# A change to a kernel

A Trainium2 kernel in raw Bass. Each change is traced through the code before it is run; then its result is given, and at the end why.

## The inputs

From the reference program:

~~~python
D_MODEL = 2048
BATCH = 1
SEQ = 256
DEPTH = 1
N_MIXERS = 2
N_HEADS = 16
HEAD_DIM = 128
N_KV_GROUPS = 4
HEADS_PER_GROUP = N_HEADS // N_KV_GROUPS
CMP_BLOCK = 32
CMP_STRIDE = 16
CMP_HIDDEN = 2 * HEAD_DIM
SEL_BLOCK = 64
SEL_TOPK = 16
WINDOW = 512
Q_BLOCK = 128
N_GATES = 3
KV_WIDTH = N_KV_GROUPS * HEAD_DIM
NSA_IN_COLS = N_HEADS * HEAD_DIM + 6 * KV_WIDTH + N_GATES * N_HEADS
REL_BUCKETS = 32
REL_MAX_DIST = 128
SSM_GROUP = 16
SSM_GROUPS = D_MODEL // SSM_GROUP
SSM_STATE = 64
D_FF = ((8 * D_MODEL + 2) // 3 + 255) // 256 * 256
N_NSA_LAYERS = (DEPTH + N_MIXERS - 1) // N_MIXERS
N_S5_LAYERS = DEPTH // N_MIXERS
RMS_EPS = 1e-6
NEG_INF = -1e30
FORCE_SCORE = 1e9
CHUNK = 64
MLSTM_HEADS = 8
MLSTM_WIDTH = D_MODEL
MLSTM_HEAD_DIM = MLSTM_WIDTH // MLSTM_HEADS
QK_CONV_WIDTH = 4
POOL_GROUPS = 4
POOL_WIDTH = D_MODEL // 2
POOL_GROUP_DIM = POOL_WIDTH // POOL_GROUPS
POOL_WINDOWS = (2, 4, 8, 16)
_drawn_inputs = setup_inputs
def setup_inputs(seed=0):
    out = dict(first_inputs(seed))
    for name, value in second_inputs(seed + 1).items():
        if name != "x":
            out[name + "_2"] = value
    return out
def setup_inputs(seed=0):
    import zlib
    import numpy as np
    out = dict(_drawn_inputs(seed))
    spreads = {}
    factors = {'mix_norm_g': 3.259,
     'cmp_pos_k': 7.917,
     'mlstm_i_bias_2': 64.0,
     'qk_conv_b_2': 8.0,
     'mlstm_norm_w_2': 3.088,
     'ffn_norm_g': 4.253,
     'cmp_pos_v': 2.715}
    for name, (base, spread) in spreads.items():
        noise = np.random.default_rng([zlib.crc32(name.encode()), seed]).standard_normal(out[name].shape)
        drawn = base * np.exp(spread * noise) if base else spread * noise
        out[name] = jnp.asarray(drawn.astype(out[name].dtype))
    for name, factor in factors.items():
        out[name] = (out[name] * factor).astype(out[name].dtype)
    return out
~~~

## The kernel

This version passes the check below. Parts that the changes do not touch are left out, as marked.

~~~python
import math
from contextlib import ExitStack, contextmanager
import numpy as np
import concourse.bass as bass
from concourse import mybir
F32 = mybir.dt.float32
F32R = mybir.dt.float32r
ACT = mybir.ActivationFunctionType
ALU = mybir.AluOpType
P = 128
S = 256
D = 2048
TT = S // P
KT = D // P
# ... lines 15 to 25 left out
EPS = 1e-6
NEG = -1e30
BLK, FT = 512, 4
HB, HT = BLK // 2, FT // 2
CC = 1024
NB = KT // 2
ND = FKT // 2
RING = 4
# ... lines 34 to 36 left out
NMG = 3 * NB + NB // 2
# ... lines 38 to 41 left out
C_OUT = C_Q + 4 * NB
# ... lines 43 to 45 left out
C_MG = C_ML + 1 + 4 * NML
C_WO = C_MG + 4 * NMG
CHUNKS = C_WO + 4 * NB
NARROW = (C_G1, C_ML + NB)
B_KV, B_G1, B_VC, B_Q = 0, 8, 9, 13
B_OUT = B_Q + 2 * GROUPS
B_UP = B_OUT + 6
B_DOWN = B_UP + 4 * NUP
B_ML = B_DOWN + 8
B_MG = B_ML + 1 + 4 * 12
B_WO = B_MG + 4 * 8
NO_CROSS_Q, NO_CROSS_UP, NO_CROSS_ML = 2, 8, 16
LOW = 64
TRI = P + S
KC = 16
K1 = KC + S
O_SEL, O_CMP, O_WIN = 0, TRI, TRI + 32
PCOLS = O_WIN + TRI
# ... lines 64 to 70 stand in the diff
def real(gi, n):
    return n < HPG and (not isinstance(gi, int) or gi * HPG + n >= 0)
class Pos:
    def __init__(self, base, i=0, n=0):
        if isinstance(i, int):
            base, i, n = base + i * n, 0, 0
        assert n % RING == 0
        self.base, self.i, self.n = base, i, n
    def at(self, j):
        return self.base + j if self.n == 0 else self.i * self.n + (self.base + j)
    def slot(self, j):
        return (self.base + j) % RING
    def lap(self, j):
        lap = (self.base + j) // RING
        return lap if self.n == 0 else self.i * (self.n // RING) + lap
    def exists(self, j):
        return self.n != 0 or self.base + j < CHUNKS
    def after_first_lap(self, j):
        return self.n != 0 or self.base + j >= RING
class Chain:
    def __init__(self, engine, done):
        self.engine, self.done, self.start, self.k, self.i, self.per = engine, done, 0, 0, 0, 0
    def link(self, instruction):
        self.k += 1
        instruction.then_inc(self.done, 1)
        base = self.start + self.k
        self.engine.wait_ge(self.done, base if isinstance(self.i, int) else self.i * self.per + base)
# ... lines 98 to 106 left out
def program(nc, d):
    ctx = ExitStack()
    def sb(name, shape, dt=F32, scope=ctx):
        return scope.enter_context(nc.sbuf_tensor(name, shape, dt))
    def sem(name):
        return ctx.enter_context(nc.semaphore(name))
    raw = [sb(f"raw{n}", [P, CC]) for n in range(RING)]
    w_hl = [sb(f"w_hl{n}", [P, 2, CC], F32R) for n in range(RING)]
    x_hl = sb("x_hl", [P, KT, 2, S], F32R)
# ... lines 116 to 127 stand in the diff
        v_sw = sb("v_sw", [P, 2, TT, GROUPS * DH], scope=s1)
        bias = sb("bias", [P, HEADS, S + TT * NC], scope=s1)
        gate = sb("gate", [P, HEADS, 3, TT], scope=s1)
        g_sig = sb("g_sig", [3 * HEADS, S], scope=s1)
        q_t = sb("q_t", [P, HPG, S], scope=s1)
# ... lines 133 to 163 left out
    with ExitStack() as s3:
# ... lines 165 to 167 left out
        with ExitStack() as s3a:
# ... lines 169 to 186 left out
            dec = sq[:, 0:3, :].rearrange("p a b -> p (a b)").rearrange("p (n c) -> p n c", n=2)
            hn = cq[:, :, 3:S + 3]
        with ExitStack() as s3b:
            m_hl = sb("m_hl", [P, KT, 2, S], F32R, scope=s3b)
            m_a = sb("m_a", [P, FT, S], scope=s3b)
# ... lines 192 to 199 stand in the diff
    g_row = vm[0:MH, 1, P:P + S]
    sets = [ctx.enter_context(nc.psum_tensor(f"set{n}", [P, 2 * BLK], F32)) for n in range(2)]
    m_01 = ctx.enter_context(nc.psum_tensor("misc01", [P, 2 * BLK], F32))
    m = [m_01[:, 0:BLK], m_01[:, BLK:2 * BLK]] + [ctx.enter_context(nc.psum_tensor(f"misc{n}", [P, BLK], F32)) for n in (2, 3)]
    u_dram = nc.dram_tensor("u_dram", [HEADS, 2 * S], F32, kind="Internal").ap()
    raw_ready = [sem(f"raw_ready{n}") for n in range(RING)]
    hi_ready, lo_ready = sem("hi_ready"), sem("lo_ready")
    chunks_done = sem("chunks_done")
    taken = sem("taken")
    crossed = sem("crossed")
    x_in = [sem(f"x_in{n}") for n in range(4)]
    hi_half = sem("hi_half")
    gains_in, rel_in, small_in = sem("gains_in"), sem("rel_in"), sem("small_in")
    consts, ones_ready = sem("consts"), sem("ones_ready")
    dve_own, act_own, pool_own = sem("dve_own"), sem("act_own"), sem("pool_own")
    xh_ready, x_ready = sem("xh_ready"), sem("x_ready")
    sq_ready, stats_ready, stats_sum = sem("sq_ready"), sem("stats_ready"), sem("stats_sum")
    var_ready, rms_ready = sem("var_ready"), sem("rms_ready")
    rel_done, u_ready, u_out, bias_in = sem("rel_done"), sem("u_ready"), sem("u_out"), sem("bias_in")
    gates_sig, gates_done, gates_ready = sem("gates_sig"), sem("gates_done"), sem("gates_ready")
    blk_in_ready, blk_h_ready, blk_ready = sem("blk_in_ready"), sem("blk_h_ready"), sem("blk_ready")
    hid_ready, hid_done, hid_copied, kvc_sum, kvc_ready = sem("hid_ready"), sem("hid_done"), sem("hid_copied"), sem("kvc_sum"), sem("kvc_ready")
    vg_ready, bg_in = sem("vg_ready"), sem("bg_in")
    scores_done, masked, exps_done = sem("scores_done"), sem("masked"), sem("exps_done")
    share_ready, probs_ready = sem("share_ready"), sem("probs_ready")
    pt_done, pt_ready, o_done, o_ready = sem("pt_done"), sem("pt_ready"), sem("o_done"), sem("o_ready")
    up_sig, up_prod, fh_ready, f_ready = sem("up_sig"), sem("up_prod"), sem("fh_ready"), sem("f_ready")
    cur_in, cur_free, decay_in = sem("cur_in"), sem("cur_free"), sem("decay_in")
    first_normed, gates_normed = sem("first_normed"), sem("gates_normed")
    z_sig, pool_done, pool_ready, mix_done = sem("z_sig"), sem("pool_done"), sem("pool_ready"), sem("mix_done")
    yb_made, ybh_ready, yb_ready = sem("yb_made"), sem("ybh_ready"), sem("yb_ready")
    conv_ready, conv_sig, qkv_ready = sem("conv_ready"), sem("conv_sig"), sem("qkv_ready")
    gt_done, g2_pre, g2_log, g2_f, f_done, g_ready, g_row_done, g_row_ready, g_bc_done, decay_arg, decay_ready = (
        sem("gt_done"), sem("g2_pre"), sem("g2_log"), sem("g2_f"), sem("f_done"), sem("g_ready"), sem("g_row_done"),
        sem("g_row_ready"), sem("g_bc_done"), sem("decay_arg"), sem("decay_ready"))
    ms_done, mp_ready, mpt_done, mpt_ready = sem("ms_done"), sem("mp_ready"), sem("mpt_done"), sem("mpt_ready")
    mh_sum = sem("mh_sum")
    mh_done, mh_ready, mh_sq, mn_done = sem("mh_done"), sem("mh_ready"), sem("mh_sq"), sem("mn_done")
    dec_ready = sem("dec_ready")
    mn_var, mn_root, o_sig, zg_sig = sem("mn_var"), sem("mn_root"), sem("o_sig"), sem("zg_sig")
# ... lines 240 to 247 stand in the diff
        both = sets[unit % 2][:, :].rearrange("p (f m s) -> p f m s", f=HT, m=2)
        return both[:, :, 0, :], both[:, :, 1, :]
    def row(n):
        return rms[:, n, 0:S]
    def rows(n, count=FT):
        return row(n).unsqueeze(1).to_broadcast([P, count, S])
    def col(n, t):
        return rms[:, n, S + t:S + t + 1]
    def flat(ap):
        return ap.rearrange("p a b -> p (a b)")
    def parts(at, j):
        w, whole = w_hl[at.slot(j)], raw[at.slot(j)][:, :]
        if at.n == 0 and at.at(j) in NARROW:
            both = w[:, :, :].rearrange("p a c -> p (a c)").rearrange("p (k a c) -> p k a c", k=KT, a=2)
# ... lines 262 to 267 stand in the diff
        unit = B_ML + 1 + 2 * b
        return Pos(C_ML + 1 + b * NB, i, NML), (unit + 12 * i if isinstance(i, int) else i * 12 + unit)
    def ml_set(i, b):
        return (B_ML + (0 if isinstance(i, int) and i == 0 and b == 0 else 1)) % 2
    @block.sync
    def _(sp):
        def load(c, slot):
            sp.dma_start(raw[slot][:, :], d["weights"][c]).then_inc(raw_ready[slot], 16)
        def load_x(n):
            sp.dma_start(h[:, 4 * n:4 * n + 4, :], d["x"][:, 4 * n:4 * n + 4, :]).then_inc(x_in[n], 16)
# ... lines 278 to 284 left out
        for n in range(RING):
            sp.wait_ge(lo_ready, n + 1)
# ... lines 287 to 289 left out
        with sp.Fori(2, CHUNKS // RING) as i:
            for n in range(RING):
                sp.wait_ge(lo_ready, i * RING + (n - RING + 1))
                load(i * RING + n, n)
# ... lines 294 to 303 stand in the diff
        g = nc.gpsimd
        for dst, name in ((rel[0:BUCKETS, :], "rel"), (ohd[:, :], "ohd")):
            pool.dma_start(dst, d[name]).then_inc(rel_in, 16)
        own.link(g.memset(rel[BUCKETS:BUCKETS + 1, :], 1.0))
        own.link(g.memset(ident[:, :], 0.0))
        g.affine_select(out=ident[:, :], in_=ident[:, :], compare_op=ALU.not_equal, fill=1.0, base=0,
                        pattern=[[-1, P]], channel_multiplier=1).then_inc(consts, 1)
        pool.wait_ge(chunks_done, 2)
# ... lines 312 to 323 left out
        def load_bias(gi):
            pool.dma_start(bias_g[:, :, :], bias[:, bass.ds(gi * HPG, HPG), :]).then_inc(bg_in, 16)
# ... lines 326 to 347 left out
        with pool.Fori(1, GROUPS - 1) as gi:
            group(gi)
        group(GROUPS - 1, last_group=True)
        pool.wait_ge(chunks_done, C_ML)
        for dst, name in ((sel, "sel"), (causal, "causal"), (tri, "tri"), (g_bias[:, :], "g_bias")):
            pool.dma_start(dst, d[name]).then_inc(decay_in, 16)
        pool.dma_start(cur[:, :], d["cur"][0]).then_inc(cur_in, 16)
        pool.wait_ge(decay_ready, MH // 2)
        g.tensor_copy(dec[:, :, :], decay[:, 0:2, :]).then_inc(dec_ready, 1)
        with pool.Fori(1, 4) as i:
# ... lines 358 to 368 stand in the diff
        a = nc.scalar.activation
        def split(at, j):
            if not at.exists(j):
                return
            act.wait_ge(raw_ready[at.slot(j)], (at.lap(j) + 1) * 16)
            if at.after_first_lap(j):
                act.wait_ge(chunks_done, at.at(j) - (RING - 1))
            high, _, whole = parts(at, j)
            a(high, whole, ACT.Copy).then_inc(hi_ready, 1)
        def take_cross(done, unit, src, dst):
            act.wait_ge(chunks_done, done)
            if not isinstance(unit, int) or unit > 0:
                act.wait_ge(taken, unit)
            a(dst, src, ACT.Copy).then_inc(crossed, 1)
        def splits(at, count, extras=None, unit=None, the_set=0):
            for j in range(count):
                split(at, j + AHEAD)
                if unit is not None and j == count // 2:
                    take_cross(at.at(j), unit, sums(the_set)[1], cross[:, :, :])
                if extras and j in extras:
                    extras[j]()
            if unit is not None:
                take_cross(at.at(count), unit + 1, sums(the_set + 1)[1], cross[:, :, :])
        def operand(kt, n):
            gain = gain2[:, kt] if n is None else gains[:, n, kt]
            a(x_hl[:, kt, 0, :], h[:, kt, :], ACT.Copy, scale=gain).then_inc(xh_ready, 1)
        def root(n, count):
            act.wait_ge(var_ready, count)
            a(rms[:, n, :], rtmp[:, :], ACT.Sqrt).then_inc(rms_ready, 1)
        def square(dst, src, free, scale=1.0):
            if free is not None:
                act.wait_ge(stats_ready, free)
            return a(dst, src, ACT.Square, scale=scale)
        act.dma_start(gains[:, :, :], d["gains"]).then_inc(gains_in, 16)
# ... lines 403 to 414 left out
        a(w_hl[0][:, 0, 0:BLK], raw[0][:, 0:BLK], ACT.Copy).then_inc(hi_half, 1)
        operand(bass.ds(2, 1), MIX)
        operand(bass.ds(3, 1), MIX)
        a(w_hl[0][:, 0, BLK:], raw[0][:, BLK:], ACT.Copy).then_inc(hi_ready, 1)
# ... lines 419 to 421 left out
        def square_x(n):
            square(x_sq[n], h[:, 4 * n:4 * n + 4, :], None).then_inc(sq_ready, 1)
# ... lines 424 to 428 left out
        for n in range(2):
            def blk_high(n=n):
                act.wait_ge(blk_in_ready, 2 * n + 2)
                a(blk_hl[:, n, :, 0:GROUPS * NC], blk_in[:, :, :, :].rearrange("p l g c -> p l (g c)"),
                  ACT.Copy).then_inc(blk_h_ready, 1)
# ... lines 434 to 446 left out
        def exps(gi, n):
            act.wait_ge(masked, gi * HPG + (n + 1))
            pr = prob[n % 2]
            for b, t, lo, w in ((1, 0, O_SEL, P), (1, 1, O_SEL + P, S), (0, 0, O_CMP, NC),
                                (0, 1, O_CMP + 16, NC), (2, 0, O_WIN, P), (2, 1, O_WIN + P, S)):
                last = a(pr[:, lo:lo + w], pr[:, lo:lo + w], ACT.Exp, bias=ntop[:, b, t:t + 1],
                         accum_out=total[n % 2][:, b, t:t + 1])
# ... lines 454 to 489 left out
        def up(i, first):
# ... lines 491 to 495 left out
            a(f_hl[:, bass.ds(i * FT, FT), 0, :], f_b[:, :, :], ACT.Copy).then_inc(fh_ready, 1)
# ... lines 497 to 499 left out
        for i in range(2):
            for b in range(2):
# ... lines 502 to 506 left out
                square(sq[:, :, :], h[:, bass.ds(i * (2 * FT) + b * FT, FT), :], free).then_inc(sq_ready, 1)
# ... lines 508 to 510 left out
                last.then_inc(sq_ready, 1)
# ... lines 512 to 514 left out
        def ya_high(i):
            act.wait_ge(ya_made, i + 1)
            a(ya_hl[:, bass.ds(i * FT, FT), 0, :], hn, ACT.Copy).then_inc(yah_ready, 1)
        def mlstm(i, first):
# ... lines 519 to 533 left out
            def yb_high():
                act.wait_ge(yb_made, i + 1)
                a(yb_hl[:, bass.ds(i * 2, 2), 0, :], t2[:, 2:4, :], ACT.Copy).then_inc(ybh_ready, 1)
# ... lines 537 to 539 left out
            def decays(pair):
                act.wait_ge(decay_arg, 1)
                for k in (2 * pair, 2 * pair + 1):
                    for t in range(TT):
                        part = decay[:, k, t * P:(t + 1) * P + t * P]
# ... lines 545 to 553 left out
            def take_pmt(n):
                act.wait_ge(mpt_done, i * 2 + (n + 1))
                a(pm_t[:, :], m[1][:, 0:TRI], ACT.Copy).then_inc(mpt_ready, 1)
            def square_heads(n):
                act.wait_ge(mh_ready, i * 2 + (n + 1))
                a(t2[:, 2 * n:2 * n + 2, :], hn[:, 2 * n:2 * n + 2, :], ACT.Square).then_inc(mh_sq, 1)
            def head_root(n):
                act.wait_ge(mn_var, i * 2 + (n + 1))
                a(stat[:, n, :], stat[:, n, :], ACT.Sqrt).then_inc(mn_root, 1)
# ... lines 563 to 568 left out
        with act.Fori(1, 4) as i:
            mlstm(i, False)
        def merge(i, extras=None):
# ... lines 572 to 576 left out
            a(m_b[:, :, :], m_b[:, :, :], ACT.Sigmoid).then_inc(gb_sig, 1)
            splits(Pos(C_MG + 2 * NB, i, NMG), NB, None, i * 8 + (B_MG + 4), B_MG)
            splits(Pos(C_MG + 3 * NB, i, NMG), NB // 2, None, i * 8 + (B_MG + 6), B_MG)
            act.wait_ge(mg_made, i + 1)
            a(m_hl[:, bass.ds(i * FT, FT), 0, :], m_t[:, :, :], ACT.Copy).then_inc(mh2_ready, 1)
# ... lines 582 to 604 stand in the diff
        v = nc.vector
        tt, stt = v.tensor_tensor, v.scalar_tensor_tensor
        def split(at, j):
            if not at.exists(j):
                return
            dve.wait_ge(hi_ready, at.at(j) + 1)
            high, low, whole = parts(at, j)
            tt(low, whole, high.bitcast(F32), ALU.subtract).then_inc(lo_ready, 1)
        def splits(at, count, extras=None, urgent=None, half=None):
            for j in range(count):
                if urgent and j in urgent:
                    urgent[j]()
                split(at, j + AHEAD)
                if half and j == count // 2:
                    dve.wait_ge(chunks_done, at.at(count // 2))
                    half()
                if extras and j in extras:
                    extras[j]()
            dve.wait_ge(chunks_done, at.at(count))
        def psum(number):
            return sets[number % 2][:, :].rearrange("p (f s) -> p f s", f=FT)
        def summed(dst, unit, the_set, no_cross):
            dve.wait_ge(crossed, unit + (1 - no_cross))
            return tt(dst, sums(the_set)[0], cross[:, :, :], ALU.add)
        def halves(dst):
            return [dst[:, h * HT:(h + 1) * HT, :] for h in range(2)]
        def operand(kt, n, count):
            gain = gain2[:, kt] if n is None else gains[:, n, kt]
            dve.wait_ge(xh_ready, count)
            stt(x_hl[:, kt, 1, :], h[:, kt, :], gain, x_hl[:, kt, 0, :].bitcast(F32),
                ALU.mult, ALU.subtract).then_inc(x_ready, 1)
        def variance(count, bank=0, width=S + TT):
            dve.wait_ge(stats_sum, count)
            own.link(v.tensor_scalar(rtmp[:, 0:width], m[bank][:, 0:width], 1.0 / D, EPS, ALU.mult, ALU.add))
            v.reciprocal(rtmp[:, 0:width], rtmp[:, 0:width]).then_inc(var_ready, 1)
        v.memset(ones[:, :], 1.0).then_inc(ones_ready, 1)
# ... lines 641 to 650 left out
        tt(w_hl[0][:, 1, BLK:], raw[0][:, BLK:], w_hl[0][:, 0, BLK:].bitcast(F32), ALU.subtract).then_inc(lo_ready, 1)
# ... lines 652 to 655 left out
        def add_x_squares(dst, src, count):
            dve.wait_ge(sq_ready, count)
            own.link(tt(x_sq[dst], x_sq[dst], x_sq[src], ALU.add))
        def add_squares(src, k, count, first):
            dve.wait_ge(sq_ready, count)
            own.link(tt(src[:, 0:2, :], src[:, 0:2, :], src[:, 2:4, :], ALU.add))
            if first:
                last = tt(stat[:, k, :], src[:, 0, :], src[:, 1, :], ALU.add)
            else:
                own.link(tt(src[:, 0, :], src[:, 0, :], src[:, 1, :], ALU.add))
                last = tt(stat[:, k, :], stat[:, k, :], src[:, 0, :], ALU.add)
            last.then_inc(stats_ready, 1)
        def take(unit, the_set, no_cross, dst, norm, scale=None):
            own.link(summed(dst, unit, the_set, no_cross))
            if scale is None:
                tt(dst, dst, rows(norm, HT), ALU.mult).then_inc(taken, 1)
            else:
                stt(dst, dst, scale, rows(norm, HT), ALU.mult, ALU.mult).then_inc(taken, 1)
        def take_block(at, unit, the_set, no_cross, dst, norm, scale=None, free=None, **steps):
# ... lines 675 to 681 left out
        def take_tokens(number, dsts, norm, width=BLK):
# ... lines 683 to 689 left out
        def first_half():
            dve.wait_ge(u_out, 16)
            summed(kv_c[:, 0, 0:HT, :], B_KV, B_KV, 0).then_inc(taken, 1)
# ... lines 693 to 695 left out
        def low_sums():
            dve.wait_ge(chunks_done, NB - 1)
# ... lines 698 to 712 left out
        for n in range(2):
# ... lines 714 to 726 left out
            def take_keys(half, n=n):
                unit = B_KV + 4 + 2 * n + half
# ... lines 729 to 800 left out
        def take_head(gi, n):
            head = gi * HPG + n
            dve.wait_ge(o_done, head + 1)
            halves = "p (t s) -> p t s"
# ... lines 805 to 832 left out
        def out_block(n):
            kts = bass.ds(n * FT, FT)
# ... lines 835 to 842 left out
        for n, extras in ((2, {0: lambda: out_block(1), 1: lambda: out_operands(1, B_OUT + 2), 2: h_squares(0), 5: h_squares(1)}),
                          (3, {1: lambda: out_operands(2, B_OUT + 4), 5: h_squares(2)})):
            unit = B_OUT + 2 * n - 2
            splits(Pos(C_OUT + n * NB), NB, extras,
                   half=lambda n=n, unit=unit: add_to_h(unit, bass.ds(n * FT, HT)))
            add_to_h(unit + 1, bass.ds(n * FT + HT, HT))
        out_operands(3, B_OUT + 6)
        def up(i, first):
# ... lines 851 to 866 left out
            kts = bass.ds(i * FT, FT)
# ... lines 868 to 873 left out
        for j in range(4):
            unit = B_DOWN + 2 * j
            splits(Pos(C_DOWN + j * ND), ND, final_squares(j - 1) if j else None,
                   half=lambda unit=unit, j=j: add_to_h(unit, bass.ds(j * FT, HT)))
# ... lines 878 to 893 left out
        def ya_low(i):
            dve.wait_ge(yah_ready, i + 1)
            kts = bass.ds(i * FT, FT)
            tt(ya_hl[:, kts, 1, :], hn, ya_hl[:, kts, 0, :].bitcast(F32), ALU.subtract).then_inc(ya_ready, 1)
        def mlstm(i, first):
# ... lines 899 to 917 left out
            else:
# ... lines 919 to 921 left out
                splits(at, NB, {0: lambda: zg_times_z(i - 1), 1: lambda: zg_times_sigmoid(i - 1), 3: lambda: ya_low(i - 1)},
                       half=take_u)
# ... lines 924 to 945 left out
            def arguments(pair):
                dve.wait_ge(g_bc_done, pair + 1)
                for k in (2 * pair, 2 * pair + 1):
                    src = m[pair][:, (k % 2) * S:(k % 2) * S + S]
                    for t in range(TT):
                        part = slice(t * P, (t + 1) * P + t * P)
# ... lines 952 to 971 left out
            def yb_low():
                dve.wait_ge(ybh_ready, i + 1)
                kts = bass.ds(i * 2, 2)
# ... lines 975 to 1019 left out
            def head_probs(n):
# ... lines 1021 to 1025 left out
                for t in range(TT):
                    part = slice(t * P, (t + 1) * P + t * P)
# ... lines 1028 to 1033 left out
                for t in range(TT):
                    part = slice(t * P, (t + 1) * P + t * P)
# ... lines 1036 to 1040 left out
            def head_sum(n):
                dve.wait_ge(mh_sq, i * 2 + (n + 1))
                tt(t2[:, 2 * n, :], t2[:, 2 * n, :], t2[:, 2 * n + 1, :], ALU.add).then_inc(mh_sum, 1)
            def head_var(n):
                dve.wait_ge(mn_done, i * 2 + (n + 1))
                own.link(v.tensor_scalar(stat[:, n, :], m[3][:, 0:S], 1.0 / MD, EPS, ALU.mult, ALU.add))
                v.reciprocal(stat[:, n, :], stat[:, n, :]).then_inc(mn_var, 1)
# ... lines 1048 to 1065 left out
            splits(ml_block(i, 5)[0], NB,
                   {0: lambda: head_sum(0), 2: lambda: head_out(1), 3: lambda: head_var(0), 4: lambda: head_sum(1),
                    5: lambda: head_norm(0), 6: lambda: head_var(1), 7: together(lambda: head_norm(1), gate_out)},
                   half=lambda: take_z(0))
# ... lines 1070 to 1074 left out
        def merge(i, extras=None):
# ... lines 1076 to 1084 left out
            splits(Pos(C_MG + 2 * NB, i, NMG), NB, half=lambda: first_gated(B_MG + 4, m_a, ga_sig))
            gated(B_MG + 4, m_a, 1)
            splits(Pos(C_MG + 3 * NB, i, NMG), NB // 2, half=lambda: first_gated(B_MG + 6, m_b, gb_sig))
            gated(B_MG + 6, m_b, 1)
            dve.wait_ge(taken, i * 8 + (B_MG + 8))
            tt(m_t[:, :, :], m_a[:, :, :], m_b[:, :, :], ALU.add).then_inc(mg_made, 1)
            dve.wait_ge(mh2_ready, i + 1)
            kts = bass.ds(i * FT, FT)
            tt(m_hl[:, kts, 1, :], m_t[:, :, :], m_hl[:, kts, 0, :].bitcast(F32), ALU.subtract).then_inc(m_ready, 1)
# ... lines 1094 to 1117 stand in the diff
        def await_set(number):
            if isinstance(number, int):
                if number > 1:
                    pe.wait_ge(taken, number - 1)
            else:
                pe.wait_ge(taken, number - 1)
        def block_features(at, j, out, hl, kts, first):
            pe.wait_ge(lo_ready, at.at(j) + 1)
            w = w_hl[at.slot(j)]
            for k, kt in enumerate(kts):
                for f in range(FT):
                    c = slice(k * BLK + f * P, k * BLK + (f + 1) * P)
                    o = out[:, f * S:(f + 1) * S]
                    starts = first and k == 0 and f % 2 == 0
                    mm(o, w[:, 0, c], hl[:, kt, 0, :], start=starts, stop=False, skip_group_check=True)
                    mm(o, w[:, 0, c], hl[:, kt, 1, :], start=False, stop=False, skip_group_check=True)
                    last = mm(o, w[:, 1, c], hl[:, kt, 0, :], start=False, stop=True, skip_group_check=True)
            return last
        def block_tokens(at, j, out, hl, kts, first):
            pe.wait_ge(lo_ready, at.at(j) + 1)
            w = w_hl[at.slot(j)]
            for k, kt in enumerate(kts):
                for t in range(TT):
                    o = out[:, t * BLK:(t + 1) * BLK]
                    c = slice(k * BLK, (k + 1) * BLK)
                    x = slice(t * P, (t + 1) * P)
# ... lines 1144 to 1149 stand in the diff
            tiles = [(k, kt, f) for k, kt in enumerate(kts) for f in range(HT)]
            def high():
                for k, kt, f in tiles:
                    c = slice(k * HB + f * P, k * HB + (f + 1) * P)
                    last = mm(out[:, f * 2 * S:(f + 1) * 2 * S], w[:, 0, c], hl[:, kt, :, :], start=first and k == 0, stop=low_first,
                              skip_group_check=True)
                return last
            def low():
                pe.wait_ge(lo_ready, at.at(j) + 1)
                for k, kt, f in tiles:
                    c = slice(k * HB + f * P, k * HB + (f + 1) * P)
                    last = mm(out[:, f * 2 * S + S:(f + 1) * 2 * S], w[:, 1, c], hl[:, kt, 0, :], start=False,
                              stop=not low_first, skip_group_check=True)
# ... lines 1163 to 1168 left out
        def unit_tokens(at, j, out, hl, kts, first, low_first):
            w = w_hl[at.slot(j)]
            tiles = [(k, kt, t) for k, kt in enumerate(kts) for t in range(TT)]
            pe.wait_ge(lo_ready, at.at(j) + 1)
# ... lines 1173 to 1187 left out
        def chunk(at, j, wait, emit):
            pe.wait_ge(hi_ready, at.at(j) + 1)
            if wait:
                pe.wait_ge(*wait)
            emit().then_inc(chunks_done, 1)
        def unit(at, j0, number, the_set, n, ready, hl, emit, steps, first_wait=None):
# ... lines 1194 to 1197 left out
            for j in range(n):
                kts = range(4 * j, 4 * j + 4)
# ... lines 1200 to 1203 left out
        def gemm(at, number, the_set, n=NB, ready=None, hl=x_hl, emit=(unit_features, unit_features), steps=None,
                 first_wait=None):
            for half in range(2):
                unit(at, half * (n // 2), number + half, the_set + half, n // 2, ready if half == 0 else None, hl,
                     emit[half], steps, first_wait if half == 0 else None)
        def narrow(at, out):
            pe.wait_ge(lo_ready, at.at(0) + 1)
            w = w_hl[at.slot(0)][:, :, :].rearrange("p a c -> p (a c)")
            for kt in range(KT):
                last = mm(out[:, 0:2 * S], w[:, kt * 2 * LOW:(kt + 1) * 2 * LOW], x_hl[:, kt, :, :], start=kt == 0, stop=kt == KT - 1,
                          skip_group_check=True)
            last.then_inc(chunks_done, 1)
# ... lines 1216 to 1220 left out
        def relative():
            pe.wait_ge(rel_in, 32)
            pe.wait_ge(consts, 1)
            mm(m[3][0:HEADS, :], rel[:, :], ohd[:, :], start=True, stop=True).then_inc(rel_done, 1)
        def stats(k, bank, count):
            pe.wait_ge(stats_ready, count)
# ... lines 1227 to 1229 left out
            last.then_inc(stats_sum, 1)
        def first_chunk(j):
# ... lines 1232 to 1244 left out
            for k, kt, f in tiles:
                c = slice(k * HB + f * P, k * HB + (f + 1) * P)
                last = mm(out[:, f * 2 * S + S:(f + 1) * 2 * S], w[:, 1, c], x_hl[:, kt, 0, :], start=False, stop=True,
                          skip_group_check=True)
# ... lines 1249 to 1263 left out
        def compression(at, j, out, n, kts):
            pe.wait_ge(lo_ready, at.at(j) + 1)
            w = w_hl[at.slot(j)]
            for k, kt in enumerate(kts):
                last = mm(out, blk_hl[:, n, kt, :], w[:, :, k * CH:(k + 1) * CH], start=kt == 0, stop=kt == CB - 1,
                          skip_group_check=True)
# ... lines 1270 to 1347 left out
        gemm(Pos(C_Q), B_Q, B_Q, steps={2: hidden, 4: compressed}, first_wait=B_VC + 1)
# ... lines 1349 to 1354 left out
        at, slot = Pos(C_OUT), 0
        for block_no, j0, count in ((0, 0, 6), (1, 0, 6), (0, 6, 2), (1, 6, 2)):
            for j in range(j0, j0 + count):
                kts = (2 * j, 2 * j + 1)
# ... lines 1359 to 1374 left out
        with pe.Fori(0, 2) as i:
            for b in range(2):
                gemm(Pos(C_DOWN + b * ND, i, 2 * ND), i * 4 + (B_DOWN + 2 * b), B_DOWN, n=ND, hl=f_hl,
                     ready=(lambda kt: (f_ready, kt // FT + 1)) if b == 0 else None)
        def mlstm(i, first):
# ... lines 1380 to 1383 left out
            gemm(at, number, ml_set(i, 0), emit=(unit_tokens, unit_features),
                 ready=operand_ready(2 * KT) if first else None, steps={5: norms} if first else None)
# ... lines 1386 to 1419 left out
            def forget_sums():
# ... lines 1421 to 1423 left out
                mm(m[3][:, MH:2 * MH], tri, g_t[:, 0, 1, :], start=False, stop=True).then_inc(f_done, 1)
# ... lines 1425 to 1472 left out
            def head_squares(n):
# ... lines 1474 to 1476 left out
                mm(m[3][:, 0:S], ones[:, :], t2[:, 2 * n, :], start=True, stop=True).then_inc(mn_done, 1)
            gemm(ml_block(i, 4)[0], ml_block(i, 4)[1], ml_set(i, 4),
                 steps={1: lambda: head_scores(0), 3: lambda: head_transposes(0), 4: lambda: head_values(0),
                        5: lambda: head_scores(1), 7: lambda: head_transposes(1)})
            gemm(ml_block(i, 5)[0], ml_block(i, 5)[1], ml_set(i, 5),
# ... lines 1482 to 1485 left out
        with pe.Fori(0, 4) as i:
            gemm(Pos(C_MG, i, NMG), i * 8 + B_MG, B_MG)
            gemm(Pos(C_MG + NB, i, NMG), i * 8 + (B_MG + 2), B_MG)
            gemm(Pos(C_MG + 2 * NB, i, NMG), i * 8 + (B_MG + 4), B_MG, hl=ya_hl,
# ... lines 1490 to 1505 stand in the diff
    if n < exact:
        return n
    large = np.log(np.float32(n) / np.float32(exact)) / np.float32(math.log(MAX_DIST / exact))
    return min(exact + int(np.float32(large) * np.float32(BUCKETS - exact)), BUCKETS - 1)
def shape_constants():
# ... lines 1511 to 1516 left out
    t = np.arange(S).reshape(TT, P).T
# ... lines 1518 to 1534 left out
def blocks(w):
    k, n = w.shape
    return w.reshape(k // (2 * P), 2, P, n // BLK, BLK).transpose(3, 0, 2, 1, 4).reshape(n // BLK, k // (2 * P), P, CC)
def halves(w):
    k, n = w.shape
    return w.reshape(k // (4 * P), 4, P, n // BLK, 2, HB).transpose(3, 4, 0, 2, 1, 5).reshape(n // BLK, k // (2 * P), P, CC)
def lay_out(a):
    def vec(x):
        return x.reshape(-1, P).T
# ... lines 1544 to 1546 left out
    part = [w_in[:, kvw + n * k_width:kvw + (n + 1) * k_width] for n in range(6)]
    first = halves(part[0])[0].reshape(2, NB // 2, P, CC).transpose(1, 0, 2, 3).reshape(NB, P, CC)
    stream = [first] + [halves(part[n])[0] for n in (1, 2, 4)]
# ... lines 1550 to 1556 left out
        stream.append(np.stack([blocks(part[n])[0], compress], axis=1).reshape(2 * NB, P, CC))
# ... lines 1558 to 1566 left out
    at = 0
    cols = {}
    for name, width in (("q", D), ("k", D), ("v", D), ("o", D), ("z", D), ("gates", 2 * MH), ("u", len(POOLS) * PG),
                        ("zb", len(POOLS) * PG), ("ga", D), ("gb", D)):
        cols[name] = w2[:, at:at + width]
        at += width
    big = {n: halves(cols[n]) for n in ("q", "k", "v", "o", "z", "ga", "gb")}
    for i in range(4):
        uz = np.concatenate([cols["u"][:, i * PG:(i + 1) * PG], cols["zb"][:, i * PG:(i + 1) * PG]], axis=1)
        stream.append(halves(uz)[0])
        if i == 0:
            stream.append(gate_chunk(cols["gates"]))
        stream += [big[n][i] for n in ("q", "k", "v", "o", "z")]
# ... lines 1580 to 1586 stand in the diff
    cur = np.concatenate([
        conv.transpose(2, 4, 1, 3, 0).reshape(4, P, 2 * FT * 5),
        a["mlstm_norm_w_2"][0].reshape(4, FT, P).transpose(0, 2, 1),
        a["pool_scale_2"][0].reshape(4, 2, P).transpose(0, 2, 1),
        a["pool_w_2"][0].reshape(4, 2, P, PG).transpose(0, 2, 1, 3).reshape(4, P, 2 * PG),
        band.reshape(4, TT, P, S).transpose(0, 2, 1, 3).reshape(4, P, TT * S),
    ], axis=2)
    return {
# ... lines 1595 to 1601 stand in the diff
        "g_bias": np.broadcast_to(np.concatenate([a["mlstm_i_bias_2"][0], a["mlstm_f_bias_2"][0]]), (P, 2 * MH)),
        "cur": cur,
        **constants,
    }
def kernel(**inputs):
    import concourse.bacc as bacc
    from concourse.bass_utils import run_bass_kernel_spmd
# ... lines 1609 to 1615 stand in the diff
~~~

## The check

Each version is built for the chip and then run in the instruction-level simulator with its race detector on. The run must end, and the outputs must be finite and agree with the reference within bounds. A version can fail by a data race, a semaphore race, a deadlock, NaN or inf, wrong values, a read of memory that it has not written, or a refusal by the build. The simulator fills memory that was never written with NaN and refuses most reads of bytes that still belong to an earlier tile. The race detector takes semaphore waits and drains, with what follows from them, as order. Queue order serves between TensorE's matmuls and transposes, except in the row-tile case below; on another engine it does not order a compute instruction's write after an earlier compute instruction's read, whatever the distance. It also counts as data races, when nothing orders them, two engines on one PSUM bank and 32-partition quadrant, reads included; two matmuls from different row tiles of one tiling mode into one bank and quadrant; and two Pool instructions in which different Q7 cores both read or both write the same 16 partitions, the cores being counted from each operand's start partition. A wait on an engine's compute instruction covers its earlier compute instructions. Most reads of SBUF or PSUM bytes last written under another tensor's name are refused, padding included.

## Change 1, to the kernel above

~~~diff
--- before.py
+++ after.py
@@ -64,7 +64,7 @@
 Q_CONV, K_CONV, N_W, P_SC, P_W = 0, 20, 40, 44, 46
 P_BAND = P_W + TT * PG
 CUR = P_BAND + TT * S
-MIX, FFN, FINAL, PRE, POST = range(5)
+MIX, FFN, FINAL, PRE = range(4)
 WARM_UP = 14
 ATT_SLOTS = 12
 ML_LINKS = 32
@@ -116,12 +116,12 @@
     h = sb("h", [P, KT, S])
     ident = sb("ident", [P, P])
     ones = sb("ones", [P, P])
-    gains = sb("gains", [P, 5, KT])
+    gains = sb("gains", [P, 4, KT])
     gain2 = sb("gain2", [P, KT])
     stat = sb("stat", [P, 2, S])
     sq = sb("sq", [P, FT, S])
     cross = sb("cross", [P, HT, S])
-    rms = sb("rms", [P, 5, S + TT])
+    rms = sb("rms", [P, 4, S + TT])
     rtmp = sb("rtmp", [P, S + TT])
     with ExitStack() as s1:
         k_all = sb("k_all", [P, GROUPS, KC + 2 * S], scope=s1)
@@ -192,8 +192,13 @@
             m_b = sb("m_b", [P, FT, S], scope=s3b)
             m_t = sb("m_t", [P, FT, S], scope=s3b)
     with ExitStack() as s4:
-        out_t = sb("out_t", [P, KT, S], scope=s4)
-        y_t = sb("y_t", [P, KT, S], scope=s4)
+        y_t = sb("y_t", [P, TT, D], scope=s4)
+        h_t = sb("h_t", [P, TT, 2, BLK], scope=s4)
+        post_row = sb("post_row", [P, D], scope=s4)
+        post_sq = sb("post_sq", [P, TT, 4], scope=s4)
+        post_part = sb("post_part", [P, TT], scope=s4)
+        post_var = sb("post_var", [P, TT], scope=s4)
+        post = sb("post", [P, TT], scope=s4)
     sel = oz[0:MH, :, :].rearrange("p a b -> p (a b)")
     causal = vm[:, 0, 0:TRI]
     tri = vm[:, 1, 0:P]
@@ -240,8 +245,10 @@
     ya_made, yah_ready, ya_ready = sem("ya_made"), sem("yah_ready"), sem("ya_ready")
     ga_sig, gb_sig, mg_made, mh2_ready, m_ready = (
         sem("ga_sig"), sem("gb_sig"), sem("mg_made"), sem("mh2_ready"), sem("m_ready"))
+    post_in, half_out, out_taken, out_squared = sem("post_in"), sem("half_out"), sem("out_taken"), sem("out_squared")
+    first_out_ready, ht_done, ht_taken = sem("first_out_ready"), sem("ht_done"), sem("ht_taken")
+    post_var_ready, post_ready, y_scaled = sem("post_var_ready"), sem("post_ready"), sem("y_scaled")
     y_ready, y2_ready, y_out = sem("y_ready"), sem("y2_ready"), sem("y_out")
-    out_sq, y_scaled = sem("out_sq"), sem("y_scaled")
     k_flat = k_all[:, :, :].rearrange("p g k -> p (g k)")
     x_sq = [sq[:, :, :], q_t[:, :, :]] + [k_flat[:, n * FT * S:(n + 1) * FT * S].rearrange("p (a s) -> p a s", s=S) for n in range(2)]
     def sums(unit):
@@ -262,6 +269,8 @@
             return both[:, :, 0, :], both[:, :, 1, :], whole.rearrange("p (k c) -> p k c", k=KT)
         return w[:, 0, :], w[:, 1, :], whole
     block = ctx.enter_context(nc.Block())
+    def piece(tile, t, q):
+        return tile[:, t, q * BLK:(q + 1) * BLK]
     def ml_block(i, b):
         if isinstance(i, int) and i == 0 and b == 0:
             return Pos(C_ML), B_ML
@@ -294,10 +303,11 @@
         for c in range(CHUNKS // RING * RING, CHUNKS):
             sp.wait_ge(lo_ready, c - RING + 1)
             load(c, c % RING)
-        for n, ready, count in ((0, y_ready, 1), (1, y_ready, 2), (2, y2_ready, 1), (3, y_ready, 3)):
+        for t, q, ready, count in ((0, 0, y_ready, 1), (0, 1, y_ready, 2), (0, 2, y2_ready, 1), (1, 0, y_ready, 3),
+                                   (0, 3, y2_ready, 2), (1, 1, y_ready, 4), (1, 3, y2_ready, 3), (1, 2, y_ready, 5)):
             sp.wait_ge(ready, count)
-            sp.dma_start(d["out"][:, 4 * n:4 * n + 4, :], y_t[:, 4 * n:4 * n + 4, :]).then_inc(y_out, 16)
-        sp.wait_ge(y_out, 64)
+            sp.dma_start(piece(d["out"], t, q), piece(y_t, t, q)).then_inc(y_out, 16)
+        sp.wait_ge(y_out, 8 * 16)
     @block.gpsimd
     def _(pool):
         own = Chain(pool, pool_own)
@@ -358,11 +368,11 @@
             pool.wait_ge(cur_free, i)
             g.tensor_copy(dec[:, :, :], decay[:, bass.ds(i * 2, 2), :]).then_inc(dec_ready, 1)
             pool.dma_start(cur[:, :], d["cur"][i]).then_inc(cur_in, 16)
-        pool.wait_ge(rms_ready, 5)
-        pool.wait_ge(y_scaled, 3)
-        part = y_t[:, 2 * FT:3 * FT, :]
-        own.link(g.tensor_tensor(part, part, rows(POST), ALU.mult))
-        g.tensor_tensor(part, part, h[:, 2 * FT:3 * FT, :], ALU.add).then_inc(y2_ready, 1)
+        pool.wait_ge(chunks_done, C_WO)
+        pool.dma_start(post_row[:, :], bass.AP(tensor=d["post"].tensor, offset=0, ap=[[0, P], [1, D]])).then_inc(post_in, 16)
+        for n, (t, q) in enumerate(((0, 2), (0, 3), (1, 3))):
+            pool.wait_ge(y_scaled, n + 1)
+            g.tensor_tensor(piece(y_t, t, q), piece(y_t, t, q), h_t[:, t, q - 2, :], ALU.add).then_inc(y2_ready, 1)
     @block.scalar
     def _(act):
         own = Chain(act, act_own)
@@ -582,23 +592,42 @@
         merge(0, {0: lambda: zg_sigmoid(3), 2: lambda: ya_high(3)})
         with act.Fori(1, 4) as i:
             merge(i)
-        def scale_y(n):
-            act.wait_ge(taken, B_WO + 2 * n + 2)
-            for kt in range(n * FT, (n + 1) * FT):
-                last = a(y_t[:, kt, :], out_t[:, kt, :], ACT.Copy, scale=gains[:, POST, kt:kt + 1])
-            last.then_inc(y_scaled, 1)
-        def square_out(n):
-            act.wait_ge(taken, B_WO + 2 * n + 2)
-            square(sq[:, :, :], out_t[:, n * FT:(n + 1) * FT, :], n + 13).then_inc(sq_ready, 1)
-        for n in range(4):
-            splits(Pos(C_WO + n * NB), NB, {2: lambda n=n: scale_y(n - 1), 1: lambda n=n: square_out(n - 1)} if n else None,
-                   B_WO + 2 * n, B_WO)
-        act.wait_ge(stats_ready, 16)
-        for k in range(2):
-            act.wait_ge(taken, B_WO + 7 + k)
-            a(sq[:, 2 * k:2 * k + 2, :], out_t[:, 3 * FT + 2 * k:3 * FT + 2 * k + 2, :], ACT.Square).then_inc(out_sq, 1)
-        root(POST, 5)
-        scale_y(3)
+        def take_rows(n):
+            act.wait_ge(ht_done, n + 1)
+            for t in range(TT):
+                last = a(h_t[:, t, n, :], m[2 * t + n][:, :], ACT.Copy)
+            last.then_inc(ht_taken, 1)
+        def square_out(n, t):
+            if n < 3:
+                act.wait_ge(chunks_done, C_WO + (n + 1) * NB)
+            elif t == 0:
+                act.wait_ge(half_out, 1)
+            else:
+                act.wait_ge(chunks_done, CHUNKS)
+            a(flat(sq[:, 0:2, :]), sets[(B_WO + n) % 2][:, t * BLK:(t + 1) * BLK], ACT.Square,
+              accum_out=post_sq[:, t, n:n + 1]).then_inc(out_squared, 1)
+        def scale_out(t, q):
+            a(piece(y_t, t, q), piece(y_t, t, q), ACT.Copy, scale=post[:, t:t + 1]).then_inc(y_scaled, 1)
+        def post_root(t):
+            act.wait_ge(post_var_ready, t + 1)
+            a(post[:, t:t + 1], post_var[:, t:t + 1], ACT.Sqrt).then_inc(post_ready, 1)
+        def squares_out(n):
+            return {t: lambda t=t: square_out(n, t) for t in range(TT)}
+        splits(Pos(C_WO), NB, {4: lambda: take_rows(0), 6: lambda: take_rows(1)})
+        splits(Pos(C_WO + NB), NB, squares_out(0))
+        splits(Pos(C_WO + 2 * NB), NB, squares_out(1))
+        splits(Pos(C_WO + 3 * NB), NB, squares_out(2) | {2: lambda: a(stat[:, 0, 0:1], ones[:, 0:1], ACT.Sqrt)})
+        square_out(3, 0)
+        square_out(3, 1)
+        post_root(0)
+        act.wait_ge(post_ready, 1)
+        act.wait_ge(out_taken, 7)
+        scale_out(0, 2)
+        scale_out(0, 3)
+        post_root(1)
+        act.wait_ge(post_ready, 2)
+        act.wait_ge(out_taken, 8)
+        scale_out(1, 3)
     @block.vector
     def _(dve):
         own = Chain(dve, dve_own)
@@ -1094,24 +1123,47 @@
         merge(0, {0: lambda: zg_times_z(3), 1: lambda: zg_times_sigmoid(3), 3: lambda: ya_low(3)})
         with own.loop(1, 4, 8) as i:
             merge(i)
-        def out_taken(n, half):
-            kt = n * FT + half * HT
-            unit = B_WO + 2 * n + half
-            summed(out_t[:, kt:kt + HT, :], unit, unit, NO_CROSS_ML).then_inc(taken, 1)
-        def first_layer_out(kt):
-            stt(h[:, kt, :], h[:, kt, :], gains[:, FINAL, kt:kt + 1], row(FINAL), ALU.mult, ALU.mult)
-        for n in range(4):
-            splits(Pos(C_WO + n * NB), NB, {j: lambda kt=n * FT + j: first_layer_out(kt) for j in range(FT)} |
-                   ({5: lambda n=n: add_squares(sq, 0, 16 + n, n == 1)} if n else {}),
-                   half=lambda n=n: out_taken(n, 0))
-            out_taken(n, 1)
-        variance(5, width=S)
-        dve.wait_ge(rms_ready, 5)
-        for n in (0, 1, 3):
-            dve.wait_ge(y_scaled, n + 1)
-            part = y_t[:, n * FT:(n + 1) * FT, :]
-            own.link(tt(part, part, rows(POST), ALU.mult))
-            tt(part, part, h[:, n * FT:(n + 1) * FT, :], ALU.add).then_inc(y_ready, 1)
+        def first_layer_out(j):
+            for kt in (2 * j + KT // 2, 2 * j + KT // 2 + 1):
+                kt %= KT
+                last = stt(h[:, kt, :], h[:, kt, :], gains[:, FINAL, kt:kt + 1], row(FINAL), ALU.mult, ALU.mult)
+            last.then_inc(first_out_ready, 1)
+        def take_out(n, t):
+            tt(piece(y_t, t, n), sets[(B_WO + n) % 2][:, t * BLK:(t + 1) * BLK], post_row[:, n * BLK:(n + 1) * BLK],
+               ALU.mult).then_inc(out_taken, 1)
+        def takes_out(n):
+            return {t: lambda t=t: take_out(n, t) for t in range(TT)}
+        def first_squares():
+            dve.wait_ge(out_squared, 6)
+            own.link(v.tensor_reduce(post_part[:, :], post_sq[:, :, 0:3], mybir.AxisListType.X, ALU.add))
+            own.link(v.tensor_scalar(post_part[:, :], post_part[:, :], 1.0 / D, EPS, ALU.mult, ALU.add))
+        def post_variance(t):
+            dve.wait_ge(out_squared, 7 + t)
+            own.link(stt(post_var[:, t:t + 1], post_sq[:, t, 3:4], 1.0 / D, post_part[:, t:t + 1], ALU.mult, ALU.add))
+            v.reciprocal(post_var[:, t:t + 1], post_var[:, t:t + 1]).then_inc(post_var_ready, 1)
+        def finish(t, q, rows):
+            stt(piece(y_t, t, q), piece(y_t, t, q), post[:, t:t + 1], rows, ALU.mult, ALU.add).then_inc(y_ready, 1)
+        splits(Pos(C_WO), NB, {j: lambda j=j: first_layer_out(j) for j in range(NB)})
+        dve.wait_ge(post_in, 16)
+        splits(Pos(C_WO + NB), NB, takes_out(0))
+        splits(Pos(C_WO + 2 * NB), NB, takes_out(1))
+        splits(Pos(C_WO + 3 * NB), NB - 1, takes_out(2) | {3: first_squares})
+        dve.wait_ge(half_out, 1)
+        take_out(3, 0)
+        post_variance(0)
+        dve.wait_ge(chunks_done, CHUNKS)
+        take_out(3, 1)
+        post_variance(1)
+        dve.wait_ge(out_taken, 2 * 4)
+        dve.wait_ge(ht_done, 4)
+        dve.wait_ge(post_ready, 1)
+        finish(0, 0, m[0][:, :])
+        finish(0, 1, m[1][:, :])
+        dve.wait_ge(post_ready, 2)
+        finish(1, 0, m[2][:, :])
+        finish(1, 1, m[3][:, :])
+        dve.wait_ge(ht_taken, 2)
+        finish(1, 2, h_t[:, 1, 0, :])
     @block.tensor
     def _(pe):
         mm = nc.tensor.matmul
@@ -1144,6 +1196,20 @@
                     mm(o, hl[:, kt, 0, x], w[:, 0, c], start=first and k == 0, stop=False, skip_group_check=True)
                     mm(o, hl[:, kt, 0, x], w[:, 1, c], start=False, stop=False, skip_group_check=True)
                     last = mm(o, hl[:, kt, 1, x], w[:, 0, c], start=False, stop=True, skip_group_check=True)
+            return last
+        def block_tokens_apart(at, j, out, hl, kts):
+            pe.wait_ge(lo_ready, at.at(j) + 1)
+            w = w_hl[at.slot(j)]
+            for t in range(TT):
+                for k, kt in enumerate(kts):
+                    o = out[:, t * BLK:(t + 1) * BLK]
+                    c = slice(k * BLK, (k + 1) * BLK)
+                    x = slice(t * P, (t + 1) * P)
+                    mm(o, hl[:, kt, 0, x], w[:, 0, c], start=False, stop=False, skip_group_check=True)
+                    mm(o, hl[:, kt, 0, x], w[:, 1, c], start=False, stop=False, skip_group_check=True)
+                    last = mm(o, hl[:, kt, 1, x], w[:, 0, c], start=False, stop=True, skip_group_check=True)
+                if t == 0:
+                    last.then_inc(half_out, 1)
             return last
         def unit_features(at, j, out, hl, kts, first, low_first):
             w = w_hl[at.slot(j)]
@@ -1490,16 +1556,31 @@
                  ready=lambda kt: (ya_ready, kt // FT + 1))
             gemm(Pos(C_MG + 3 * NB, i, NMG), i * 8 + (B_MG + 6), B_MG, n=NB // 2, hl=yb_hl,
                  ready=lambda kt: (yb_ready, kt // 2 + 1))
-        with pe.Fori(0, 2) as i:
-            for b in range(2):
-                gemm(Pos(C_WO + b * NB, i, 2 * NB), i * 4 + (B_WO + 2 * b), B_WO, hl=m_hl,
-                     ready=(lambda kt: (m_ready, kt // FT + 1)) if b == 0 else None)
-        pe.wait_ge(stats_ready, 16)
-        mm(m[0][:, 0:S], ones[:, :], stat[:, 0, :], start=True, stop=False)
-        for f in range(FT):
-            pe.wait_ge(out_sq, f // 2 + 1)
-            last = mm(m[0][:, 0:S], ones[:, :], sq[:, f, :], start=False, stop=f == FT - 1)
-        last.then_inc(stats_sum, 1)
+        def rows_by_tokens(n):
+            pe.wait_ge(first_out_ready, 2 * n + 2)
+            if n >= 2:
+                pe.wait_ge(ht_taken, n - 1)
+            for t in range(TT):
+                for f in range(FT):
+                    kt = (n * FT + f + KT // 2) % KT
+                    last = nc.tensor.transpose(m[2 * t + n % 2][:, f * P:(f + 1) * P], h[:, kt, t * P:(t + 1) * P], ident[:, :])
+            last.then_inc(ht_done, 1)
+        for n in range(4):
+            if n < 2:
+                pe.wait_ge(taken, B_WO - 1 + n)
+            else:
+                pe.wait_ge(out_taken, 2 * n - 2)
+                pe.wait_ge(out_squared, 2 * n - 2)
+            at, out = Pos(C_WO + n * NB), sets[(B_WO + n) % 2]
+            for j in range(NB):
+                kts = (2 * j, 2 * j + 1)
+                wait = (m_ready, kts[1] // FT + 1) if n == 0 else None
+                if n == 3 and j == NB - 1:
+                    chunk(at, j, wait, lambda: block_tokens_apart(at, j, out, m_hl, kts))
+                else:
+                    chunk(at, j, wait, lambda: block_tokens(at, j, out, m_hl, kts, j == 0))
+                if n * NB + j in (3, 5, 7, 9):
+                    rows_by_tokens((n * NB + j - 3) // 2)
     ctx.close()
 def bucket(n):
     exact = BUCKETS // 2
@@ -1580,7 +1661,7 @@
     pa, pb = halves(a["w_proj_mlstm_2"][0]), halves(a["w_proj_pool_2"][0])
     for i in range(4):
         stream += [big["ga"][i], big["gb"][i], pa[i], pb[i]]
-    stream += list(halves(a["w_out_2"][0]))
+    stream += list(blocks(a["w_out_2"][0]))
     constants, band = shape_constants()
     conv_w, conv_b = a["qk_conv_w_2"][0], a["qk_conv_b_2"][0]
     conv = np.concatenate([conv_w, conv_b[None]], axis=0).reshape(5, 2, 4, FT, P)
@@ -1595,7 +1676,8 @@
         "x": a["x"][0].T.reshape(KT, P, S).transpose(1, 0, 2),
         "weights": np.concatenate(stream, axis=0),
         "gains": np.stack([vec(a["mix_norm_g"][0]), vec(a["ffn_norm_g"][0]), vec(a["final_norm_g"]),
-                           vec(a["norm_pre_w_2"][0]), vec(a["norm_post_w_2"][0])], axis=1),
+                           vec(a["norm_pre_w_2"][0])], axis=1),
+        "post": a["norm_post_w_2"][0].reshape(1, D),
         "rel": a["rel_bias"],
         "w2": np.stack([a["cmp_w2_k"][0].reshape(2, P, DH), a["cmp_w2_v"][0].reshape(2, P, DH)]).transpose(2, 0, 1, 3),
         "pos": np.stack([a["cmp_pos_k"][0].T, a["cmp_pos_v"][0].T], axis=1),
@@ -1609,7 +1691,7 @@
     nc = bacc.Bacc("TRN2", target_bir_lowering=False, num_devices=1)
     arrays = {f"in_{k}": np.ascontiguousarray(v) for k, v in lay_out({k: np.asarray(v) for k, v in inputs.items()}).items()}
     d = {k[3:]: nc.dram_tensor(k, v.shape, mybir.dt.from_np(v.dtype), kind="ExternalInput").ap() for k, v in arrays.items()}
-    d["out"] = nc.dram_tensor("out", (P, KT, S), F32, kind="ExternalOutput").ap()
+    d["out"] = nc.dram_tensor("out", (P, TT, D), F32, kind="ExternalOutput").ap()
     program(nc, d)
     r = run_bass_kernel_spmd(nc, [arrays], core_ids=[0])
-    return r.results[0]["out"].transpose(1, 0, 2).reshape(D, S).T.reshape(1, S, D)
+    return r.results[0]["out"].transpose(1, 0, 2).reshape(1, S, D)
~~~

### Trace

1. Hunks in order.
- Constants: `POST` goes; `gains` and `rms` shrink from 5 rows to 4.
- Scope `s4`: `out_t` goes; `y_t` becomes `[P, TT, D]`; new `h_t`, `post_row`, `post_sq`, `post_part`, `post_var`, `post`.
- Semaphores: new `post_in`, `half_out`, `out_taken`, `out_squared`, `first_out_ready`, `ht_done`, `ht_taken`, `post_var_ready`, `post_ready`; `out_sq` goes.
- `piece(tile, t, q)` slices 512 columns of token tile `t`.
- SP: eight stores on `y_ready`/`y2_ready`, final wait `y_out` 128.
- Pool: broadcast load of `post_row` after `chunks_done >= C_WO`; three adds of `h_t` into `y_t`.
- ACT: `take_rows` reads `m[0..3]`; `square_out` reads `sets[...]` into `sq` and `post_sq`; `post_root`, `scale_out`.
- DVE: `first_layer_out` rescales `h`; `take_out` reads `sets[...]`; `first_squares`, `post_variance`, `finish`.
- PE: `block_tokens_apart`; the W_out blocks run token-major; `rows_by_tokens` transposes `h` into `m`.
- Host: `blocks` for `w_out_2`, input `post`, output shape `(P, TT, D)`.

2. Numbers. S=256, TT=2, KT=16, NB=8, BLK=512, FT=4, CHUNKS=C_WO+32. Each `sets[n]` is `[P, 1024]` fp32, two banks; `[:, t*BLK:(t+1)*BLK]` is one whole bank on all 128 partitions, so on all four quadrants. `AHEAD` is defined in lines left out; only its being the same for ACT and DVE matters below.

3. PE's blocks. Block n writes `sets[(B_WO+n)%2]`. `block_tokens` uses `start=first and k == 0` for each t, so each bank gets its own first matmul at j=0. `blocks` lays a chunk out as two k-tiles of 512 columns, matching `c = slice(k*BLK, (k+1)*BLK)` and `kts = (2j, 2j+1)`. Is a set overwritten while still read? Block 2 waits `out_taken >= 2` and `out_squared >= 2`, both reads of block 0 by both engines; block 3 waits 4 and 4, block 1's reads. Blocks 0 and 1 wait `taken >= B_WO-1+n`, which matches `await_set` for the merge's last two units. Reuse by PE is closed by those waits.

4. Who reads a finished block? On ACT, `splits(Pos(C_WO + NB), NB, squares_out(0))` runs `square_out(0, 0)` at j=0: `act.wait_ge(chunks_done, C_WO + 8)`, then a Square over `sets[B_WO%2][:, 0:512]`. On DVE, the first `splits(Pos(C_WO), ...)` ends with `dve.wait_ge(chunks_done, at.at(count))`, also C_WO+8; then `dve.wait_ge(post_in, 16)`; then the second `splits` runs at j=0 `split(at, AHEAD)` and `take_out(0, 0)`, which reads `sets[B_WO%2][:, 0:512]`. Same bank, same partitions, two engines.

5. Is one read ordered after the other? `take_out` has no wait of its own and `square_out` waits only on `chunks_done` or `half_out`. DVE's last wait on ACT is in `split`: `hi_ready >= C_WO+8+AHEAD+1`. ACT increments that in `split(at, 0 + AHEAD)`, issued before `extras[0]`, so the wait covers ACT's copy of that chunk and what precedes it, and not `square_out(0, 0)`, which follows. In the other direction, ACT's waits before the Square are `raw_ready` for chunk C_WO+8+AHEAD and `chunks_done`. The load of that chunk follows `lo_ready` of the chunk four earlier; `chunks_done >= C_WO+8` follows `lo_ready` of chunk C_WO+7. Both DVE instructions come before `take_out(0, 0)`. No wait links the two reads. The Trainium skill, page "PSUM — Partial Sum Buffer", states that a ScalarE read and a VectorE read of one bank and quadrant at once raise the collision error and return wrong data, and the check counts such a pair as a data race.

6. Later trips. At j=1, DVE's `split` waits for the `hi_ready` that ACT issues after `square_out(0, 0)`, so `take_out(0, 1)` follows the first Square, but that was the other bank; `square_out(0, 1)` comes after ACT's j=1 split and meets `take_out(0, 1)` on bank 1 unordered. Blocks 1 and 2 repeat the pattern. In block 3, both `square_out(3, 0)` and `take_out(3, 0)` wait only on `half_out >= 1`, and both t=1 reads wait on `chunks_done >= CHUNKS`; `post_variance(0)` waits `out_squared >= 7`, which covers only t=0. All eight banks reads are paired this way.

7. ACT's neighbours. Each `square_out` writes `flat(sq[:, 0:2, :])`, 512 elements, matching the bank. Successive Squares write the same bytes with no wait between them, which is a second possible report; the first such pair arises at `square_out(0, 1)`, after step 5's pair. The table warm-up `a(stat[:, 0, 0:1], ones[:, 0:1], ACT.Sqrt)` writes `stat`, whose last readers are in the mLSTM part, in lines left out.

8. Transposes. `rows_by_tokens(n)` waits `first_out_ready >= 2n+2`. j=0,1 scale kt 8..11, which n=0 reads (`(0*4+f+8)%16`); j=2,3 give 12..15 for n=1; j=4,5 give 0..3 for n=2; j=6,7 give 4..7 for n=3. n=0 writes `m[0]`, `m[2]`; n=1 writes `m[1]`, `m[3]`; n=2 waits `ht_taken >= 1` before rewriting `m[0]`, `m[2]`; n=3 waits `ht_taken >= 2`. `take_rows(n)` waits `ht_done >= n+1` and reads banks PE is not then writing. So `h_t[:, t, 0]` holds q=2, `h_t[:, t, 1]` q=3, and `m[2t]`, `m[2t+1]` end with q=0, q=1, as `finish` and Pool's `q - 2` use them. The indices agree.

9. Deadlock? `take_rows(0)` sits at ACT j=4 and needs `ht_done 1`, issued after PE chunk 3, which needs DVE extras j=0,1; those need only earlier splits. `take_rows(1)` at j=6 needs PE past chunk 5 and DVE j=3. Rows n=2 after chunk 7 need DVE j=5 and `ht_taken 1`. No cycle appears. The last DVE `splits` runs `NB - 1` trips and waits CHUNKS-1; it covers the last chunk's low part provided `AHEAD` is at least 1.

10. Scope `s4` overlays earlier scopes. `post_row` loads after `chunks_done >= C_WO`; PE reads `m_hl` of `s3b` during all four blocks while `y_t` and `h_t` are written. Whether these bytes overlap depends on the sizes in `s3`, left out. `y_t` is 16 KiB and `h_t` 8 KiB, `post_row` 8 KiB: 32 KiB plus under 100 bytes against the earlier 32 KiB, so the small `post_*` tiles fall just past the old extent.

11. Tail counts. `out_taken` reaches 8, `out_squared` 8, `y_scaled` 3, `y2_ready` 3 for (0,2), (0,3), (1,3), `y_ready` 5 for (0,0), (0,1), (1,0), (1,1), (1,2). SP's table pairs each piece with the right count. `scale_out(0, ·)` waits `out_taken >= 7`, which includes `take_out(3, 0)`; `scale_out(1, 3)` waits 8. Pool's read of `h_t` follows `y_scaled`, a later ACT instruction than `take_rows`. `finish` follows `out_taken >= 8`, `ht_done >= 4` and `post_ready`. `post_sq` columns 0..2 are written before `out_squared >= 6`.

12. Weighing. Counts, indices and layouts close. The unordered ACT and DVE reads of one bank of `sets` (steps 4 to 6) have no ordering wait on any schedule and are met at the first finished W_out block. The repeated writes to `sq` come later and are of the same kind; the overlay of step 10 is undecided. The forecast is a data race, a PSUM bank conflict between `square_out(0, 0)` and `take_out(0, 0)`.

Verdict before the run: it fails with a data race (chance of passing: 4 in 100).

### Result

The version failed with a data race.

~~~text
PsumBankConflict: PSUM bank conflict (core 0): DVE READ(set0) and the earlier Activation READ(set0) both use PSUM bank 0, partitions 0-31, and nothing orders them: the earlier instruction is Activation instruction #1212 and engine DVE is only synchronized with Activation instructions through #1211.
Prior Instruction I-2614 : ACT Activation wait:S[chunks_done]>=706 out=[dt.float32@sq_set:[[1024, 128], [1, 512]], dt.float32@post_sq_set:[[8, 128], [1, 1]]] in=[dt.float32@set0_set:[[1024, 128], [1, 512]], 0, 1, 0] func=ActivationFunctionType.Square  update:S[out_squared]++1
Current Instruction I-5335 : DVE TensorTensor out=[dt.float32@y_t_set:[[4096, 128], [1, 512]]] in=[dt.float32@set0_set:[[1024, 128], [1, 512]], dt.float32@post_row_set:[[2048, 128], [1, 512]]] op=AluOpType.mult  update:S[out_taken]++1
~~~

## Trying a fix

Steps 4 to 6 found this: Activation #1212 is `square_out(0, 0)`, DVE is synchronized only through #1211, and both read `set0`, bank 0. `take_out` must await its Square, the order `summed` keeps through `crossed`. Step 7's repeated `sq` writes need an ACT wait too.

~~~diff
--- before.py
+++ after.py
@@ -605,4 +605,6 @@
             else:
                 act.wait_ge(chunks_done, CHUNKS)
+            if n + t:
+                act.wait_ge(out_squared, n * TT + t)
             a(flat(sq[:, 0:2, :]), sets[(B_WO + n) % 2][:, t * BLK:(t + 1) * BLK], ACT.Square,
               accum_out=post_sq[:, t, n:n + 1]).then_inc(out_squared, 1)
@@ -1130,4 +1132,5 @@
             last.then_inc(first_out_ready, 1)
         def take_out(n, t):
+            dve.wait_ge(out_squared, n * TT + t + 1)
             tt(piece(y_t, t, n), sets[(B_WO + n) % 2][:, t * BLK:(t + 1) * BLK], post_row[:, n * BLK:(n + 1) * BLK],
                ALU.mult).then_inc(out_taken, 1)
~~~

Square (n, t) is increment 2n+t+1 of `out_squared`, so each of the eight DVE reads follows its ACT read, and each Square follows the one before. No cycle appears: a Square needs only finished chunks and earlier Squares, and block n+1 on PE needs only block n-1's reads. The remaining risk is a fault hidden behind the first, such as the undecided overlay of step 10; the later counts recheck cleanly, so passing is likely. Chance of passing: 84 in 100.

The patched version passed the check.

The run confirms the patch: `take_out` now follows its own Square in all eight pairs. It cures the fault; the two waits were not run apart, nor the patched version on a chip. Waiting on `out_taken` in `square_out` in place of the DVE wait would also order each pair; that is not run.

"Only finished chunks" is false: `square_out(3, 0)` waits on `half_out`. "Needs only block n-1's reads" omits the chunks' waits on `hi_ready` and `lo_ready` and the waits in `rows_by_tokens`. Naming `square_out(0, 0)` is likely: `C_WO` rests on left-out lines.

## Why change 1 failed

Two engines must not access one PSUM bank and quadrant at once, reads included; the rule is in the Trainium skill, page "PSUM — Partial Sum Buffer". Before the change, `summed` waited on `crossed` and `take_cross` on `taken`, which kept the two readers of a set apart. On a chip, overlapping reads raise a collision error and return wrong data (not run).

The trace in hindsight. The forecast was right. Steps 4 and 5 decided it: both readers follow the same `chunks_done` count, and `hi_ready` covers only the copy before the Square. Step 2 says that only `AHEAD`'s being the same on both engines matters, yet step 9 needs it to be at least 1. Step 7 goes too far: it says that successive Squares write `sq` with no wait between them, which holds only for the two Squares of one block. `square_out(1, 0)` waits `chunks_done >= C_WO+16`, which follows DVE's low part of chunk C_WO+15 and so ACT's `hi_ready` copy of that chunk, issued after `square_out(0, 1)` if `AHEAD` is at most 5; the later blocks go the same way.

The patched version orders every Square after the one before it, so whether the unwaited pairs within a block would be reported alone is not run. Step 9 rested on the left-out `AHEAD`, step 7 on the left-out readers of `stat`, step 10 on left-out `s3` sizes. The patched version keeps `s4` and the `stat` write unchanged and passes, which settles those last two doubts for the simulator only.

To carry over. When a change puts two engines on one PSUM bank and quadrant, reads included, check that one access waits, directly or through a chain of waits, on a semaphore raised by the other access or by a later compute instruction or an explicit drain of its engine. A shared wait on the producer, or a wait on the instruction just before the read, does not order the two.
